# Two-layer modulated residual network with attention, gated mixing, recurrence and feed-forward blocks

A Trainium2 kernel in Tile, and a series of changes to it. Each change is traced through the code, then its result is given.

The kernel keeps the residual stream `hT` in SBUF and runs, for each layer, an `ffn`, a mixer and a second `ffn`, with the `ffn` and `out_proj` products built in `mm3` from three matmuls on high and low parts. Most weights arrive through `wraw` into four rotating raw slots, `wsplit` cuts those of these products into the two parts, and results collect in two PSUM pools, `mm` and `aux`, of four banks each. From round 4 of layer 0 on, the modulation vectors `modT` are computed in the background: `fill` advances `mod_round_dve`, which scales weight rows on VectorE in eight steps a round, sums over partitions on TensorE and adds the bias. `mvec` runs any outstanding rounds that it needs before it returns its eight columns. Semaphores are generated from the order in which the code touches each tile, so a read is ordered only behind writes that the code issued before it.

## The inputs

The reference program's inputs, by name, type and shape:

~~~text
x: float32 [1, 256, 1024]
c: float32 [1, 1024]
ctx: float32 [1, 256, 1024]
c_ctx: float32 [1024]
mod_w: float32 [2, 1024, 9216]
mod_b: float32 [2, 9216]
norm_g: float32 [2, 3, 1024]
ffn_w13: float32 [2, 2, 1024, 5632]
ffn_w2: float32 [2, 2, 2816, 1024]
ab_w_in: float32 [1, 1024, 1792]
ab_gate_norm_g: float32 [1, 512]
ab_spatial_w: float32 [1, 8, 128, 128]
ab_spatial_b: float32 [1, 8, 128]
ab_q_norm_g: float32 [1, 64]
ab_k_norm_g: float32 [1, 64]
ab_w_out: float32 [1, 1024, 1024]
ml_w_in: float32 [1, 1024, 3104]
ml_conv_w: float32 [1, 3, 1024]
ml_gate_b: float32 [1, 32]
ml_out_norm_g: float32 [1, 1024]
ml_w_out: float32 [1, 1024, 1024]
final_norm_g: float32 [1024]
~~~

## The kernel

This version passes the check below. Parts that the changes do not touch are left out, as marked.

~~~python
from contextlib import ExitStack
import concourse.bass as bass
import concourse.tile as tile
from concourse import mybir
from concourse.masks import make_identity
from concourse._compat import with_exitstack
F32 = mybir.dt.float32
F32R = mybir.dt.float32r
AF = mybir.ActivationFunctionType
ALU = mybir.AluOpType
AX = mybir.AxisListType
PSUM = bass.MemoryType.PSUM
P = 128
D = 1024
KD = D // P
T = 512
HT = 256
FH = 2816
KF = FH // P
EPS = 1e-6
HD = 64
LEAD = 60
F13 = 4
F2 = 4
G13 = 3
G2 = 3.5
H13 = 3
H2 = 3.5
GROUPS = (((4, 6), (6, 10), (10, 18)), ((0, 4), (4, 6), (6, 18)))
MAXG = 12
FINK = 15
RAWPOKES = (8, 16)
OGS = {6: 2, 7: 2, 8: 2, 9: 0}
OGN = 1
POKES = (1, 3)
# ... lines 36 to 63 left out
):
# ... lines 65 to 69 left out
    const = ctx.enter_context(tc.tile_pool(name="const", bufs=1))
    zp = ctx.enter_context(tc.tile_pool(name="zp", bufs=1))
    rawp = ctx.enter_context(tc.tile_pool(name="rawp", bufs=4))
    whp = ctx.enter_context(tc.tile_pool(name="whp", bufs=4))
    tmp = ctx.enter_context(tc.tile_pool(name="tmp", bufs=2))
    mm = ctx.enter_context(tc.tile_pool(name="mm", bufs=4, space=PSUM))
    aux = ctx.enter_context(tc.tile_pool(name="aux", bufs=4, space=PSUM))
    def bank(name="ps"):
        return mm.tile([P, 512], F32, tag="mm", name=name)
    def abank(name="pa"):
        return aux.tile([P, 512], F32, tag="aux", name=name)
    def wraw(src, k0, nk, c0, ncol, p=None):
        raw = (p or rawp).tile([P, 2048], F32, tag="raw", name="raw", bufs=7 if p else 4)
        v = raw[:, : nk * ncol].rearrange("p (k c) -> p k c", c=ncol)
        nc.sync.dma_start(
            out=v,
            in_=src[k0 * P : (k0 + nk) * P, c0 : c0 + ncol].rearrange("(k p) c -> p k c", p=P),
        )
        return v
    def wsplit(view, a, b):
        hi_t = whp.tile([P, 1024], F32R, tag="whi", name="whi")
        lo_t = whp.tile([P, 1024], F32R, tag="wlo", name="wlo")
        hi = hi_t[:, : a * b].rearrange("p (a b) -> p a b", b=b)
        lo = lo_t[:, : a * b].rearrange("p (a b) -> p a b", b=b)
        act.copy(hi, view)
        dve.tensor_tensor(lo, view, hi.bitcast(F32), op=ALU.subtract)
        return hi, lo
    def mm3(ps, ah, al, bh, bl, start, stop):
        pe.matmul(ps, ah, bh, start=start, stop=False)
        pe.matmul(ps, ah, bl, start=False, stop=False)
        pe.matmul(ps, al, bh, start=False, stop=stop)
    def tr(out_ps, in_sb, n=P):
        pe.transpose(out_ps, in_sb, ident[:n, :n])
    def rstd_of(dst, src, scale):
        n = dst.shape[-1]
        dve.tensor_scalar(dst, src, scale, EPS, op0=ALU.mult, op1=ALU.add)
        pool.tensor_tensor(dst, dst, mhalf[: dst.shape[0], :n], op=ALU.pow)
    ident = const.tile([P, P], F32, name="ident")
    make_identity(nc, ident)
    ones = const.tile([P, P], F32, name="ones")
    dve.memset(ones, 1.0)
    onehot = const.tile([P, MAXG + 31], F32, name="onehot")
    dve.memset(onehot, 0.0)
    dve.memset(onehot[:, MAXG - 1 : MAXG], 1.0)
    mhalf = const.tile([P, 16], F32, name="mhalf")
    dve.memset(mhalf, -0.5)
    xstack = ctx.enter_context(ExitStack())
    xin = xstack.enter_context(tc.tile_pool(name="xin", bufs=4))
    xts = []
    for t in range(4):
        src = x[0] if t < 2 else cx[0]
        xt = xin.tile([P, D], F32, tag="xt", name="xt")
        nc.sync.dma_start(out=xt, in_=src[(t % 2) * P : (t % 2 + 1) * P, :])
        xts.append(xt)
    rows = tmp.tile([100, P], F32, tag="rows", name="rows", bufs=1)
    nc.sync.dma_start(out=rows[0:8], in_=c.rearrange("o (r p) -> (o r) p", p=P))
    nc.sync.dma_start(out=rows[8:16], in_=c_ctx.rearrange("(r p) -> r p", p=P))
    nc.sync.dma_start(out=rows[16:64], in_=norm_g.rearrange("l i (r p) -> (l i r) p", p=P))
    nc.sync.dma_start(out=rows[64:72], in_=fin_g.rearrange("(r p) -> r p", p=P))
    nc.sync.dma_start(out=rows[72:96], in_=conv_w[0].rearrange("j (r p) -> (j r) p", p=P))
    nc.sync.dma_start(out=rows[96:100], in_=gate_g[0].rearrange("(r p) -> r p", p=P))
    cols_ps = abank("cols_ps")
    tr(cols_ps[:, :100], rows, 100)
    cols = const.tile([P, 100], F32, name="cols")
    dve.tensor_copy(cols, cols_ps[:, :100])
    s_st = const.tile([P, KD, 32], F32, name="s_st")
# ... lines 136 to 142 left out
    modb = const.tile([P, 2, 72], F32, name="modb")
    for l in range(2):
        br = xin.tile([72, P], F32, tag="brows", name="brows", bufs=2)
# ... lines 146 to 149 left out
    modT = [const.tile([P, 72, 2], F32, name=f"modT{l}") for l in range(2)]
    def mod_load(l, r, p=None):
        return wraw(mod_w[l], 0, KD, r * 256, 256, p)
    def mod_round(l, r, raw):
        ps = abank("mod_ps")
        for i in range(4):
            for j in range(4):
                kh, blk = j // 2, j % 2
                pe.matmul(
                    ps[32 * j : 32 * (j + 1), :P],
                    s_st[:, kh * 4 + i, :],
                    raw[:, kh * 4 + i, blk * P : (blk + 1) * P],
                    start=(i == 0),
                    stop=(i == 3),
                    tile_position=(0, 32 * j),
                )
        sb = tmp.tile([P, P], F32, tag="mod_sb", name="mod_sb", bufs=1)
        act.copy(sb, ps[:, :P])
        pt = abank("modT_ps")
        tr(pt[:, :P], sb)
        part = tmp.tile([P, 2, 2], F32, tag="mod_part", name="mod_part")
        pv = pt[:, :P].rearrange("p (k b c) -> p k b c", k=2, b=2)[:, :, :, 0:2]
        bb = modb[:, l, 2 * r : 2 * r + 2].unsqueeze(2).to_broadcast([P, 2, 2])
        dve.tensor_tensor(part, pv[:, 0], bb, op=ALU.add)
        dve.tensor_tensor(modT[l][:, 2 * r : 2 * r + 2, :], pv[:, 1], part, op=ALU.add)
    filler = []
    group = {}
    current = [None]
    turn = [None]
    hidp = [None]
    until = [(1, 17)]
    def mod_round_dve(l, r, hp):
        acc = hp.tile([P, 2, 512], F32, tag="mod_acc", name="mod_acc", bufs=1)
        for kh in range(2):
            raw = wraw(mod_w[l], 4 * kh, 4, r * 512, 512)
            for k in range(4):
                for v in range(2):
                    s1 = s_st[:, 4 * kh + k, v : v + 1]
                    if kh == 0 and k == 0:
                        dve.tensor_scalar(acc[:, v], raw[:, k], s1, None, op0=ALU.mult)
                    else:
                        dve.scalar_tensor_tensor(acc[:, v], raw[:, k], s1, acc[:, v], op0=ALU.mult, op1=ALU.add)
                yield
        r0, n = next((a, b - a) for a, b in GROUPS[l] if a <= r < b)
        m = r - r0
        if m == 0:
            group["ps"] = abank("mod_ps")
        ps = group["ps"]
        for j in range(4):
            v, hf = j // 2, j % 2
            pe.matmul(
                ps[32 * j : 32 * (j + 1), :256],
                onehot[:, MAXG - 1 - m : MAXG + 31 - m],
                acc[:, v, hf * 256 : (hf + 1) * 256],
                start=(m == 0),
                stop=(m == n - 1),
                tile_position=(0, 32 * j),
            )
        if m < n - 1:
            return
        sb = tmp.tile([P, T], F32, tag="sil", name="mod_sb2", bufs=3)
        act.copy(sb[:, :256], ps[:, :256])
        pt = abank("modT_ps")
        for b in range(2):
            tr(pt[:, b * P : (b + 1) * P], sb[:, b * P : (b + 1) * P])
        for v in range(2):
            o = slice(4 * r0, 4 * (r0 + n))
            dve.tensor_tensor(
                modT[l][:, o, v].rearrange("p (i h b) -> p i h b", h=2, b=2),
                pt[:, :256].rearrange("p (b v h i) -> p v i h b", b=2, v=2, h=2)[:, v, :n],
                modb[:, l, o].rearrange("p (i h b) -> p i h b", h=2, b=2),
                op=ALU.add,
            )
    def fill(n=1, more=True):
        for _ in range(n):
            while True:
                if current[0] is None:
                    if not filler or filler[0] > until[0]:
                        return
                    turn[0] = filler.pop(0)
                    current[0] = mod_round_dve(*turn[0], hidp[0])
                with tc.high_priority(offset=LEAD):
                    done = next(current[0], "end") == "end"
                if done:
                    current[0] = None
                    if n == 1 and not more:
                        return
                    continue
                break
    def mvec(l, v):
        end = next((b for a, b in GROUPS[l] if a <= 2 * v + 1 < b), 0) - 1
        while current[0] is not None or filler:
            nxt_round = turn[0] if current[0] is not None else filler[0]
            if nxt_round > (l, end):
                break
            fill(1)
        return modT[l][:, v * 8 : (v + 1) * 8, :]
    def new_z(n=T):
        return tuple(zp.tile([P, KD, T + 2], F32R, tag=tag, name=tag)[:, :, :n] for tag in ("zhi", "zlo"))
    def stats_from(acc, half):
        part, last = acc["sum"], acc["last"][half]
        st = abank("st_ps")
        for t in range(2):
            c0 = half * HT + t * P
            pe.matmul(st[:, t : t + 1], part[:, c0 : c0 + P], ones[:, 0:1], start=True, stop=False)
            pe.matmul(st[:, t : t + 1], last[:, t * P : (t + 1) * P], ones[:, 0:1], start=False, stop=True)
        return st[:, 0:2]
    pend = []
    def poke():
        if pend:
            pend.pop(0)()
    def settle():
        while pend:
            poke()
    def rstd(ssq):
        rs = tmp.tile([P, 2], F32, tag="rs", name="rs")
        rstd_of(rs, ssq, 1.0 / D)
        return rs
    def spread(rs):
        bc = abank("bc_ps")
        for t in range(2):
            dg = tmp.tile([P, P], F32, tag="diag", name="diag")
            dve.tensor_scalar(dg, ident, rs[:, t : t + 1], None, op0=ALU.mult)
            pe.matmul(bc[:, t * P : (t + 1) * P], ones, dg, start=True, stop=True)
        return bc
    def norm_z(l, i, half, bc, A, ks, z):
        B = mvec(l, 3 * i)
        sl = slice(half * HT, (half + 1) * HT)
        for k in ks:
            t = tmp.tile([P, HT], F32, tag="nt", name="nt", bufs=3)
            dve.scalar_tensor_tensor(
                t, hT[:, k, sl], A[:, k, half : half + 1], bc[:, :HT], op0=ALU.mult, op1=ALU.mult
            )
            act.activation(z[0][:, k, sl], t, AF.Identity, bias=B[:, k, half : half + 1])
            dve.scalar_tensor_tensor(
                z[1][:, k, sl],
                t,
                B[:, k, half : half + 1],
                z[0][:, k, sl].bitcast(F32),
                op0=ALU.add,
                op1=ALU.subtract,
            )
    def norm_A(A, l, i, ks):
        n = ks.stop - ks.start
        dve.scalar_tensor_tensor(
            A[:, ks],
            mvec(l, 3 * i + 1)[:, ks],
            1.0,
            ng[:, l, i, ks].unsqueeze(2).to_broadcast([P, n, 2]),
            op0=ALU.add,
            op1=ALU.mult,
        )
    def new_A(l, i):
        A = tmp.tile([P, KD, 2], F32, tag="normA", name="normA")
        norm_A(A, l, i, slice(0, KD))
        return A
    def resid(acc, d, ps, c0, n, gate):
        for half in range(2):
            a, b = max(c0, half * HT), min(c0 + n, (half + 1) * HT)
            if a >= b:
                continue
            dve.scalar_tensor_tensor(
                hT[:, d, a:b],
                ps[:, a - c0 : b - c0],
                gate[:, d, half : half + 1],
                hT[:, d, a:b],
                op0=ALU.mult,
                op1=ALU.add,
            )
        part = acc["sum"]
        if d == 0:
            act.activation(part[:, c0 : c0 + n], hT[:, d, c0 : c0 + n], AF.Square)
        elif d < KD - 1:
            sq = tmp.tile([P, T], F32, tag="sil", name="sq", bufs=3)
            act.activation(sq[:, :n], hT[:, d, c0 : c0 + n], AF.Square)
            dve.tensor_tensor(part[:, c0 : c0 + n], part[:, c0 : c0 + n], sq[:, :n], op=ALU.add)
        else:
            sq = tmp.tile([P, HT], F32, tag="sil", name="sqlast", bufs=3)
            act.activation(sq[:, :n], hT[:, d, c0 : c0 + n], AF.Square)
            acc["last"][c0 // HT] = sq
    def new_acc():
        return {"sum": tmp.tile([P, T], F32, tag="acc", name="acc", bufs=1), "last": {}}
    class Next:
        def __init__(self, l, i, halves=2):
            self.l, self.i, self.halves = l, i, halves
            self.z = None
        def prep(self):
            if self.z is None:
                self.z = new_z(T if self.halves == 2 else T + 2)
                self.A = new_A(self.l, self.i)
        def feature(self, d):
            if self.halves == 2:
                return
            if self.z is None:
                self.prep()
                B = mvec(self.l, 3 * self.i)[:, :, 0:1].to_broadcast([P, KD, 2])
                act.copy(self.z[0][:, :, T : T + 2], B)
                dve.tensor_tensor(
                    self.z[1][:, :, T : T + 2], B, self.z[0][:, :, T : T + 2].bitcast(F32), op=ALU.subtract
                )
            t = tmp.tile([P, HT], F32, tag="nt", name="nt", bufs=3)
            dve.tensor_scalar(t, hT[:, d, :HT], self.A[:, d, 0:1], None, op0=ALU.mult)
            act.copy(self.z[0][:, d, HT:T], t)
            dve.tensor_tensor(self.z[1][:, d, HT:T], t, self.z[0][:, d, HT:T].bitcast(F32), op=ALU.subtract)
        def half(self, acc, half):
            if half >= self.halves:
                return
            self.prep()
            got = {}
            def stats():
                got["rs"] = rstd(stats_from(acc, half))
            def scale():
                bc = spread(got["rs"])
                if self.halves == 1:
                    self.bc = hidp[0].tile([P, HT], F32, name="bcs")
                    act.copy(self.bc, bc[:, :HT])
                norm_z(self.l, self.i, half, bc, self.A, range(KD), self.z)
            pend.extend([stats, scale])
    class Final:
        def __init__(self):
            self.hg = None
            self.ps = {}
        def feature(self, d):
            if self.hg is None:
                self.hg = zp.tile([P, KD, T + 2], F32, tag="zhi", name="hg")
                self.ot = zp.tile([P, KD, T + 2], F32, tag="zlo", name="ot")
            dve.tensor_scalar(self.hg[:, d, :HT], hT[:, d, :HT], fing[:, d : d + 1], None, op0=ALU.mult)
        def turn(self, hf):
            for t in range(2):
                pt = abank("out_ps")
                for j in range(4):
                    tr(pt[:, j * P : (j + 1) * P], self.hg[:, hf * 4 + j, t * P : (t + 1) * P])
                self.ps[hf, t] = pt
        def finish(self, acc):
            rs = rstd(stats_from(acc, 0))
            self.turn(1)
            for hf in range(2):
                for t in range(2):
                    o = self.ot[:, hf * 2 + t, :512]
                    if t == 0:
                        act.activation(o, self.ps[hf, t], AF.Copy, scale=rs[:, t : t + 1])
                    else:
                        dve.tensor_scalar(o, self.ps[hf, t], rs[:, t : t + 1], None, op0=ALU.mult)
                    nc.sync.dma_start(out=out[0, t * P : (t + 1) * P, hf * 512 : (hf + 1) * 512], in_=o)
    def ffn(l, i, z, N, parts, nxt, fill13=0, fill2=0, first=None, raw=None, final=None):
        acc = new_acc()
        nf = [0.0]
        def tick(n):
            nf[0] += n
            while nf[0] >= 1.0:
                nf[0] -= 1.0
                fill(1)
        with tc.tile_pool(name=f"hid{l}{i}", bufs=1) as hp:
            hidp[0] = hp
            hh = hp.tile([P, KF, N], F32R, name="hh")
            hl = hp.tile([P, KF, N], F32R, name="hl")
            def hidden(f, pg, pu):
                sil = tmp.tile([P, T], F32, tag="sil", name="sil", bufs=3)
                act.activation(sil[:, :N], pg[:, :N], AF.Silu)
                dve.tensor_tensor(sil[:, :N], sil[:, :N], pu[:, :N], op=ALU.mult)
                act.copy(hh[:, f], sil[:, :N])
                dve.tensor_tensor(hl[:, f], sil[:, :N], hh[:, f].bitcast(F32), op=ALU.subtract)
            def hidden_raw(f, pg, pu):
                col = hp.tile([P, 2], F32, tag="col", name="col", bufs=2)
                gu = hp.tile([P, 2, HT], F32, tag="gu", name="gu", bufs=2)
                for n, ps in enumerate((pg, pu)):
                    dve.tensor_copy(col[:, n : n + 1], ps[:, HT : HT + 1])
                    dve.tensor_tensor(gu[:, n], ps[:, :HT], raw.bc, op=ALU.mult)
                sil = tmp.tile([P, T], F32, tag="sil", name="sil", bufs=3)
                act.activation(sil[:, :HT], gu[:, 0], AF.Silu, bias=col[:, 0:1])
                dve.scalar_tensor_tensor(sil[:, :HT], gu[:, 1], col[:, 1:2], sil[:, :HT], op0=ALU.add, op1=ALU.mult)
                act.copy(hh[:, f], sil[:, :HT])
                dve.tensor_tensor(hl[:, f], sil[:, :HT], hh[:, f].bitcast(F32), op=ALU.subtract)
            for cc in range(KF // 2):
                if cc == 0 and first is not None:
                    for j in range(2):
                        hidden(j, first[0][2 * j], first[0][2 * j + 1])
                    continue
                if cc == 1 and first is not None:
                    rg, ru = first[1]
                    hidden(2, first[0][4], first[0][5])
                else:
                    rg = wraw(w13[l, i], 0, KD, cc * 256, 256)
                    ru = wraw(w13[l, i], 0, KD, FH + cc * 256, 256)
                if cc == 0:
                    ws = [wsplit(r[:, :, j * P : (j + 1) * P], KD, P) for j in range(2) for r in (rg, ru)]
                    pss = [bank() for _ in range(4)]
                    if raw is not None:
                        order = [(a, k) for k in range(6) for a in (0, 1)]
                        order += [(a, k) for a in (0, 1) for k in (6, 7)]
                        order += [(a, k) for a in (2, 3) for k in range(KD)]
                        for n, (a, k) in enumerate(order):
                            if n in RAWPOKES:
                                poke()
                            mm3(
# ... lines 445 to 449 left out
                        continue
                    for n, (c0, c1) in enumerate(parts):
                        ko = KD if n < len(parts) - 1 else KD // 2
                        order = [(a, k) for k in range(ko) for a in range(4)]
                        order += [(a, k) for a in range(4) for k in range(ko, KD)]
                        if n == len(parts) - 1:
                            settle()
                        for a, k in order:
                            if a == 0 and k in POKES:
                                poke()
                            mm3(
# ... lines 461 to 465 left out
                else:
                    for j in range(2):
                        if cc == 1 and j == 0 and first is not None:
                            continue
                        pss = []
                        for r in (rg, ru):
                            wh, wl = wsplit(r[:, :, j * P : (j + 1) * P], KD, P)
                            ps = abank("ps") if raw is not None and cc == 1 else bank()
                            for k in range(KD):
                                mm3(ps[:, :N], wh[:, k], wl[:, k], z[0][:, k, :N], z[1][:, k, :N], k == 0, k == KD - 1)
                            pss.append(ps)
                        hidden(cc * 2 + j, *pss)
                        tick(fill13)
            gate = tmp.tile([P, KD, 2], F32, tag="gate", name="gate")
            dve.tensor_scalar(gate, mvec(l, 2 + 6 * i), 0.5, None, op0=ALU.mult)
            for dp in range(KD // 2):
                last = dp == KD // 2 - 1
                for half, (c0, c1) in enumerate([(0, HT), (HT, T)] if last and N == T else [(0, N)]):
                    pss = [bank() for _ in range(2)]
                    for k0, nk in ((0, 8), (8, 7), (15, 7)):
                        if final is not None and last and k0 == FINK:
                            final.turn(0)
                        r = wraw(w2[l, i], k0, nk, dp * 256, 256)
                        for j in range(2):
                            wh, wl = wsplit(r[:, :, j * P : (j + 1) * P], nk, P)
                            for k in range(nk):
                                kk = k0 + k
                                if half == 1 and j == 0 and kk in (2, 6):
                                    poke()
                                mm3(
                                    pss[j][:, c0:c1], wh[:, k], wl[:, k],
                                    hh[:, kk, c0:c1], hl[:, kk, c0:c1], kk == 0, kk == KF - 1,
                                )
                        if not last:
                            tick(fill2)
                        elif half == 0 and k0 == 0:
                            while current[0] is not None or (until[0] == (0, 17) and filler and filler[0] <= until[0]):
                                fill(1, more=False)
                    for j in range(2):
                        resid(acc, dp * 2 + j, pss[j][:, c0:c1], c0, c1 - c0, gate)
                        if final is not None:
                            final.feature(dp * 2 + j)
                    if last and nxt is not None:
                        nxt.half(acc, half)
            if final is not None:
                final.finish(acc)
    def fm_weights(src, c0):
        r = wraw(src, 0, KD, c0, 256)
        return [wsplit(r[:, :, j * P : (j + 1) * P], KD, P) for j in range(2)]
    def fm_body(ws, z, N, consume, between=None):
        for j in range(2):
            wh, wl = ws[j]
            ps = bank()
            for k in range(KD):
                mm3(ps[:, :N], wh[:, k], wl[:, k], z[0][:, k, :N], z[1][:, k, :N], k == 0, k == KD - 1)
                if k == 3 and N == T:
                    yield
                if k == 3 and between is not None:
                    between()
            consume(j, ps[:, :N])
            yield
    def tm_weights(src, c0):
        r = wraw(src, 0, KD, c0, 256)
        return [wsplit(r[:, 4 * s : 4 * s + 4, :], 4, 256) for s in range(2)]
    def tm_tile(ws, t, z, consume, between=None):
        ps = bank()
        o = ps[:, :256]
        sl = slice(t * P, (t + 1) * P)
# ... lines 534 to 542 left out
    def tm_body(ws, z, consume):
        for t in range(4):
            tm_tile(ws, t, z, consume)
            yield
    def stream(chunks):
        ws = chunks[0][0]()
        for n, (_, body) in enumerate(chunks):
            here = ws
            if n + 1 < len(chunks):
                ws = chunks[n + 1][0]()
            yield from body(here)
    def out_proj(load, korder, zh, zl, N, gate, nxt):
        acc = new_acc()
        for q in range(2):
            ws = []
            for dp in range(2):
                r = load(2 * q + dp)
                ws += [wsplit(r[:, :, j * P : (j + 1) * P], KD, P) for j in range(2)]
            for half, (c0, c1) in enumerate([(0, HT), (HT, T)] if N == T else [(0, N)]):
                pss = {}
                ko = (6 if N == T else 6) if q == 0 and half == 0 else 0
                def step(a, k):
                    if a not in pss:
                        pss[a] = (bank if a < 2 or N < T or ko == 0 else abank)()[:, : c1 - c0]
                    mm3(
                        pss[a], ws[a][0][:, k], ws[a][1][:, k],
                        zh[:, k, c0:c1], zl[:, k, c0:c1], k == korder[0], k == korder[-1],
                    )
                early = [(a, k) for k in korder[:ko] for a in range(4)]
                if N == T:
                    early.sort(key=lambda s: s[0] // 2)
# ... lines 574 to 577 left out
                for a in range(4):
                    for kn, k in enumerate(korder[ko:]):
                        if half == 1 and a == 0 and kn in (2, 6):
                            poke()
                        step(a, k)
                    resid(acc, q * 4 + a, pss[a], c0, c1 - c0, gate)
                    if q == 1:
                        for d in (a, 4 + a):
                            nxt.feature(d)
                if q == 1:
                    nxt.half(acc, half)
    def even_mixer(l, z, em, nxt):
        W = ab_w_in[0]
        rt = em.tile([P, 2, 2, HD], F32, name="rt")
        nc.sync.dma_start(out=rt, in_=rope_t.rearrange("(t p) a d -> p t a d", p=P))
        gb = em.tile([P, 2, HD], F32, name="gb")
        nc.sync.dma_start(out=gb[:, 0, :], in_=q_g[0].partition_broadcast(P))
        nc.sync.dma_start(out=gb[:, 1, :], in_=k_g[0].partition_broadcast(P))
        tabC = em.tile([P, 2, 2, HD], F32, name="tabC")
        tabS = em.tile([P, 2, 2, HD], F32, name="tabS")
# ... lines 598 to 605 left out
        kst = em.tile([P, 2, 2, T], F32R, name="kst")
        qst = {}
        lo64, hi64 = slice(0, 64), slice(64, 128)
        va = em.tile([P, 4, P], F32, name="va")
        cath = em.tile([P, KD, T], F32R, name="cath")
        catl = em.tile([P, KD, T], F32R, name="catl")
        qs = [em.tile([P, 512], F32, tag="qs", name=f"qs{t}", bufs=4) for t in range(4)]
        rsq = em.tile([P, 4, 8], F32, name="rsq")
        def ssq_rstd(ps, nh, dst, scale):
            n = nh * HD
            sq = em.tile([P, 256], F32, tag="qsq", name="qsq", bufs=2)
            act.activation(sq[:, :n], ps, AF.Square)
            dve.tensor_reduce(dst, sq[:, :n].rearrange("p (h d) -> p h d", d=HD), axis=AX.X, op=ALU.add)
            k = 1.0 / (scale * scale)
            dve.tensor_scalar(dst, dst, k / HD, k * EPS, op0=ALU.mult, op1=ALU.add)
            pool.tensor_tensor(dst, dst, mhalf[:, :nh], op=ALU.pow)
        def rope_g(t, ps, nh, which, dst):
# ... lines 623 to 627 left out
            s3 = tmp.tile([P, HT], F32, tag="nt", name="qs3", bufs=3)
# ... lines 629 to 640 left out
        def use_q(w):
            def f(t, ps):
                rope_g(t, ps, 4, 0, qs[t].rearrange("p (i w d) -> p i w d", w=2, d=HD)[:, :, w])
                ssq_rstd(ps, 4, rsq[:, t, 4 * w : 4 * w + 4], 0.125)
            return f
        def q_transpose(t):
            qst[t] = em.tile([P, 4, 2, P], F32R, tag="qst", name="qst", bufs=2)
# ... lines 648 to 655 left out
        def k_transpose(t):
            pt = abank("kT_ps")
            for w in range(2):
                tr(pt[:, w * P : (w + 1) * P], kss[t][:, w * P : (w + 1) * P])
            sl = slice(t * P, (t + 1) * P)
            p3 = pt[:, : 2 * P].rearrange("p (w t) -> p w t", w=2)
            act.copy(kst[:, :, 0, sl], p3)
            dve.tensor_tensor(kst[:, :, 1, sl], p3, kst[:, :, 0, sl].bitcast(F32), op=ALU.subtract)
        def use_kv(t, ps):
            act.copy(va[:, t], ps[:, P : 2 * P])
            ks = em.tile([P, 2 * P], F32, tag="ks", name="ks", bufs=3)
            kt = tmp.tile([P, HT], F32, tag="nt", name="kt", bufs=3)[:, :P]
            rs = em.tile([P, 8], F32, tag="qrs", name="krs", bufs=3)
# ... lines 669 to 699 left out
        bbc = em.tile([P, 4, P], F32, name="bbc")
# ... lines 701 to 705 left out
        wsT = em.tile([P, 8, P], F32, name="wsT")
        for g2 in range(2):
            wr = tmp.tile([P, T], F32, tag="sil", name="wr", bufs=3).rearrange("p (g s) -> p g s", g=4)
# ... lines 709 to 713 left out
        vn = [em.tile([P, 512], F32, tag="qs", name=f"vn{t}", bufs=4) for t in range(4)]
        us = {}
        def gelu2(dst, ps, n):
            w = tmp.tile([P, T], F32, tag="sil", name="gl", bufs=3)[:, :n]
            act.activation(w, ps, AF.Square)
            pool.tensor_scalar(w, w, 0.044715, 1.0, op0=ALU.mult, op1=ALU.add)
            dve.tensor_tensor(w, w, ps, op=ALU.mult)
            act.activation(w, w, AF.Tanh, scale=0.7978845608028654)
            dve.scalar_tensor_tensor(dst, w, 1.0, ps, op0=ALU.add, op1=ALU.mult)
        def use_v(cv):
            def f(t, ps):
                vt = em.tile([P, 256], F32, tag="vt", name="vt", bufs=2)
                gelu2(vt, ps, 256)
                sq = em.tile([P, 256], F32, tag="qsq", name="vsq", bufs=2)
                act.activation(sq, vt, AF.Square)
                rs = em.tile([P, 8], F32, tag="qrs", name="vrs", bufs=3)
# ... lines 730 to 739 left out
        def gate_pair(i):
# ... lines 741 to 751 left out
            at = tmp.tile([P, T], F32, tag="sil", name="at", bufs=3)
# ... lines 753 to 763 left out
        def v_part(cv):
            return (lambda: tm_weights(W, 512 + cv * 256)) if cv else (lambda: wv0), lambda ws: tm_body(ws, z, use_v(cv))
        def u_part(cv):
            us[cv] = em.tile([P, 2, T], F32, tag="u", name="u", bufs=1)
            def use_u(j, ps):
                gelu2(us[cv][:, j], ps, T)
                gate_pair(2 * cv + j)
            return (lambda: fm_weights(W, cv * 256)), lambda ws: fm_body(ws, z, T, use_u)
        def gmlp():
            return stream([v_part(0), u_part(0), v_part(1), u_part(1)])
        units = [(t, p) for t in range(4) for p in range(4)]
        st = {}
        def keys(t):
            return (0, 4) if t < 2 else (2, 2)
        def att_score(n):
# ... lines 779 to 793 left out
            mx = em.tile([P, 2], F32, tag="mx", name="mx", bufs=3)
            sm = em.tile([P, 2], F32, tag="sm", name="sm", bufs=3)
            prs = []
            for w in range(2):
# ... lines 798 to 800 left out
                pr = em.tile([P, 512], F32, tag="pr", name="pr", bufs=4)
# ... lines 802 to 809 left out
        def att_transpose(n):
# ... lines 811 to 813 left out
            for w in range(2):
# ... lines 815 to 817 left out
                pT = em.tile([P, 512], F32, tag="pT", name="pT", bufs=3)
# ... lines 819 to 848 left out
        def wout(dp):
            raw = rawp.tile([P, 2048], F32, tag="raw", name="raw")
# ... lines 851 to 874 left out
    def odd_mixer(l, z, om, nxt):
        W = ml_w_in[0]
        VW = ML_V + 2
        def conv_silu(j, ps, N, dst):
            y = om.tile([P, T], F32, tag="gt", name="cy", bufs=7)
# ... lines 880 to 889 left out
        qT = om.tile([P, 4, HT], F32, name="qT")
# ... lines 891 to 896 left out
        gw = rawp.tile([P, 2048], F32, tag="raw", name="gw")
        gwv = gw[:, :1024].rearrange("p (k c) -> p k c", c=P)
        pool.memset(gwv, 0.0)
        gbias = om.tile([P, 1], F32, name="gbias")
# ... lines 901 to 913 left out
        G = om.tile([P, T], F32, tag="gt", name="G", bufs=7)
        act.activation(G, gps, AF.Identity, bias=gbias)
        selp = om.tile([P, 2, 8, 64], F32R, name="selp")
        selh = om.tile([P, 64], F32R, name="selh")
# ... lines 918 to 923 left out
        mask = om.tile([P, 2, P], F32, name="mask")
# ... lines 925 to 928 left out
        ab = om.tile([P, T], F32, tag="gt", name="ab", bufs=7)
        dve.scalar_tensor_tensor(ab[fr], G[fr], -1.0, G[fr], op0=ALU.mult, op1=ALU.max)
        act.activation(ab[fr], ab[fr], AF.Exp, scale=-1.0)
        uu = om.tile([P, T], F32, tag="gt", name="uu", bufs=7)
        dve.tensor_scalar(uu[fr], ab[fr], 1.0, None, op0=ALU.add)
        ln = om.tile([P, T], F32, tag="gt", name="ln", bufs=7)
# ... lines 935 to 938 left out
        LI = om.tile([64, T], F32, tag="gt", name="LI", bufs=7)
        LF = om.tile([64, T], F32, tag="gt", name="LF", bufs=7)
        def reorder(dst, src, rd, rs):
            for s in range(2):
                o = dst[rd : rd + 32, s * HT : (s + 1) * HT]
                a, b = (1 - s) * HT, (2 - s) * HT
                if rd % 64 == 0:
                    dve.tensor_copy(o, src[rs : rs + 32, a:b])
                else:
                    dve.tensor_copy(o, src[rs : rs + 32, a:b][:, ::-1])
# ... lines 949 to 952 left out
        bcum = om.tile([64, T], F32, tag="gt", name="bcum", bufs=7)
# ... lines 954 to 958 left out
        M = om.tile([64, T], F32, tag="gt", name="M", bufs=7)
        mst = om.tile([64, 4], F32, name="mst")
# ... lines 961 to 969 left out
        NM = om.tile([64, T], F32, tag="gt", name="NM", bufs=7)
        dve.tensor_scalar(NM, M, -1.0, None, op0=ALU.mult)
        aN = om.tile([64, 2], F32, name="aN")
        ep = om.tile([64, T], F32, tag="gt", name="ep", bufs=7)
        aj = om.tile([64, HT], F32, name="aj")
# ... lines 975 to 982 left out
        fl = om.tile([64, HT], F32, name="fl")
        dve.tensor_tensor(fl, NM[:, HT:T], bcum[:, HT:T], op=ALU.subtract)
        act.activation(fl, fl, AF.Exp)
        pk = om.tile([P, T], F32, tag="gt", name="pk", bufs=7)
# ... lines 987 to 990 left out
        pkl = om.tile([64, 3, HT], F32, name="pkl")
# ... lines 992 to 994 left out
        nms = om.tile([P, 2, HT], F32R, name="nms")
        act.copy(nms[0:64], pkl[:, 1:3])
        dve.tensor_tensor(nms[64:128], pkl[:, 1:3], nms[0:64].bitcast(F32), op=ALU.subtract)
        def sel(d, p):
            return selp[:, d, 2 * p : 2 * p + 2, :].rearrange("r h c -> r (h c)")
        tokc = om.tile([P, 4, P], F32, name="tokc")
        tokf = om.tile([P, 2, 64], F32, name="tokf")
        adec = om.tile([P, 8, 2], F32, name="adec")
        ogT = om.tile([P, 8], F32, name="ogT")
        og = tmp.tile([8, P], F32, tag="rows", name="og", bufs=1)
# ... lines 1005 to 1021 left out
        kT = om.tile([P, 4, T], F32, name="kT")
        def k_part(ck):
            return (lambda: fm_weights(W, 512 + ck * 256)), lambda ws: fm_body(
                ws, z, T, lambda j, ps: conv_silu(4 + ck * 2 + j, ps, T, kT[:, ck * 2 + j])
            )
        vs, sgs = {}, {}
        def v_part(p):
            def body(ws):
                vs[p] = om.tile([P, 4, 2, VW], F32, tag="v", name="v", bufs=2)
                pool.memset(vs[p][:, :, :, ML_V:VW], 1.0)
                return tm_body(
                    ws, z, lambda t, ps: act.copy(vs[p][:, t, :, 0:ML_V], ps.rearrange("p (h e) -> p h e", e=ML_V))
                )
            return (lambda: tm_weights(W, 1024 + p * 256)), body
        def o_part(p):
            def body(ws):
                sgs[p] = om.tile([P, 2, HT], F32, tag="sg", name="sg", bufs=4)
                def use_o(j, ps):
                    act.activation(sgs[p][:, j], ps, AF.Sigmoid)
                    dve.tensor_scalar(sgs[p][:, j], sgs[p][:, j], ogT[:, 2 * p + j : 2 * p + j + 1], None, op0=ALU.mult)
                return fm_body(ws, z, HT, use_o)
            return (lambda: fm_weights(W, 2048 + p * 256)), body
        def kvo():
            return stream([k_part(0), k_part(1), v_part(0)] + [o_part(p) for p in range(4)] + [v_part(p) for p in range(1, 4)])
        seq = ((2, 3, 0), (3, 2, 1))
        Cs, qas = {}, {}
        def states(p):
# ... lines 1049 to 1051 left out
            ek = om.tile([P, 6, P], F32, tag="ek", name="ek", bufs=2)
# ... lines 1053 to 1062 left out
            C = om.tile([P, 2, 2, VW], F32, tag="Cst", name="Cst", bufs=2)
# ... lines 1064 to 1086 left out
            qas[p] = om.tile([P, 2, HT], F32, tag="qa", name="qa", bufs=2)
# ... lines 1088 to 1095 left out
        rh = om.tile([P, 8, HT], F32R, name="rh")
        rl = om.tile([P, 8, HT], F32R, name="rl")
        wts, hss = {}, {}
        def weights(h):
# ... lines 1100 to 1114 left out
            wt = om.tile([P, 512], F32, tag="gt", name="wt", bufs=7)
# ... lines 1116 to 1127 left out
        def combine(h):
            p, w = h // 2, h % 2
            hp = slice(64 * w, 64 * w + 64)
            hs = om.tile([P, 2, ML_V], F32, tag="hs", name="hs", bufs=3)
            ss = om.tile([P, 2], F32, tag="ss", name="ss", bufs=3)
            for t in range(2):
# ... lines 1134 to 1143 left out
                dn = om.tile([P, 2], F32, tag="dn", name="dn", bufs=4)
# ... lines 1145 to 1150 left out
                sq = om.tile([P, ML_V], F32, tag="osq", name="osq", bufs=1)
# ... lines 1152 to 1156 left out
        def readout(h):
            pt = abank("hT_ps")
            for t in range(2):
                tr(pt[:, t * P : (t + 1) * P], hss[h][:, t])
            rr = om.tile([P, HT], F32, tag="gt", name="rr", bufs=7)
            dve.tensor_tensor(rr, pt[:, :HT], sgs[h // 2][:, h % 2], op=ALU.mult)
            act.copy(rh[:, h], rr)
            dve.tensor_tensor(rl[:, h], rr, rh[:, h].bitcast(F32), op=ALU.subtract)
        g = kvo()
        def run(n):
            for _ in range(n):
                next(g, None)
# ... lines 1169 to 1197 left out
    hT = const.tile([P, KD, T], F32, name="hT")
    stat = const.tile([P, 4], F32, name="stat")
    pre = [(v * 4 + g) for g in range(4) for v in (1, 0)]
    raws = {}
    for t in range(4):
        xt = xts[t]
        sq = xin.tile([P, D], F32, tag="raw", name="sq", bufs=7)
# ... lines 1205 to 1215 left out
    A = tmp.tile([P, KD, 2], F32, tag="normA", name="normA")
    bcs = []
    for half in range(2):
        b = xin.tile([P, HT], F32, tag="bc", name="bc", bufs=2)
# ... lines 1220 to 1223 left out
    wraws = [rawp.tile([P, 2048], F32, tag="raw", name="raw0", bufs=4).rearrange("p (k c) -> p k c", c=256) for _ in wcol]
    first = [bank() for _ in range(4)] + [abank() for _ in range(2)]
    wsp = []
    for a in range(6):
        wp, nb = (whp, 4) if a < 4 else (xin, 2)
        wsp.append(
            [
                wp.tile([P, 1024], F32R, tag=tg, name=tg, bufs=nb).rearrange("p (k c) -> p k c", c=P)
# ... lines 1232 to 1234 left out
    def load_w(i, ks, cs):
        nc.sync.dma_start(
            out=wraws[i][:, ks, cs],
            in_=w13[0, 0][ks.start * P : ks.stop * P, wcol[i] + cs.start : wcol[i] + cs.stop].rearrange("(k p) c -> p k c", p=P),
        )
    def step(a, k):
        mm3(first[a], wsp[a][0][:, k], wsp[a][1][:, k], z[0][:, k], z[1][:, k], k == 0, k == KD - 1)
    def mod_part(g):
# ... lines 1243 to 1249 left out
        for k in range(2 * g, 2 * g + 2):
            for half in range(2):
                norm_z(0, 0, half, bcs[half], A, range(k, k + 1), z)
        for a, (i, o) in enumerate(where):
            src = wraws[i][:, ks, o : o + P]
# ... lines 1255 to 1257 left out
    for g in range(4):
        if g < 3:
            mod_part(g + 1)
        order = [(a, k) for k in (2 * g, 2 * g + 1) for a in range(6)] if g < 3 else [(a, k) for a in range(6) for k in (6, 7)]
        for a, k in order:
            step(a, k)
    for i in (2, 3):
        load_w(i, slice(0, KD), slice(P, 256))
    first = (first, wraws[2:])
    xstack.close()
    HALVES = [(0, HT), (HT, T)]
    filler.extend([(0, r) for r in range(4, 18)] + [(1, r) for r in range(18)])
    nxt = Next(0, 1)
    until[0] = (0, 17)
    ffn(0, 0, z, T, [(0, T)], nxt, fill13=F13, fill2=F2, first=first)
    z = nxt.z
    nxt = Next(0, 2)
    with tc.tile_pool(name="em", bufs=1) as em:
        even_mixer(0, z, em, nxt)
    z = nxt.z
    nxt = Next(1, 0)
    until[0] = (1, 17)
    ffn(0, 1, z, T, HALVES, nxt, fill13=G13, fill2=G2)
    z = nxt.z
    nxt = Next(1, 1)
    until[0] = (1, 17)
    ffn(1, 0, z, T, HALVES, nxt, fill13=H13, fill2=H2)
    z = nxt.z
    nxt = Next(1, 2, 1)
    with tc.tile_pool(name="om", bufs=1) as om:
        odd_mixer(1, z, om, nxt)
    ffn(1, 1, nxt.z, HT, [(0, HT)], None, raw=nxt, final=Final())
ML_V = 128
def _rope_tables():
    import numpy as np
    axis = HD // 2
    inv = (10000.0 ** (-np.arange(0, axis, 2, dtype=np.float32) / np.float32(axis))).astype(np.float32)
    tok = np.arange(HT)
    row, col = (tok // 64).astype(np.float32), (tok % 64).astype(np.float32)
    ar, ac = row[:, None] * inv, col[:, None] * inv
    tab = np.zeros((HT, 2, HD), np.float32)
    tab[:, 0] = np.concatenate([np.cos(ar), np.cos(ar), np.cos(ac), np.cos(ac)], axis=1)
    tab[:, 1] = np.concatenate([-np.sin(ar), np.sin(ar), -np.sin(ac), np.sin(ac)], axis=1)
    return tab
_INS = [
# ... lines 1303 to 1306 left out
_OUTS = [((1, 256, 1024), "float32")]
def kernel(**inputs):
    import numpy as _np
    import concourse.bacc as _bacc
    import concourse.tile as _tile
# ... lines 1312 to 1317 left out
    for name, a in vals.items():
        arrays[f"in_{name}_dram"] = a
        args.append(nc.dram_tensor(f"in_{name}_dram", a.shape, _mybir.dt.from_np(a.dtype), kind="ExternalInput").ap())
    for i, (shape, dtype) in enumerate(_OUTS):
        dt = _mybir.dt.from_np(_np.dtype(dtype))
        args.append(nc.dram_tensor(f"out_{i}_dram", shape, dt, kind="ExternalOutput").ap())
# ... lines 1324 to 1328 left out
~~~

## The check

Each version is built for the chip and then run in the instruction-level simulator with its race detector on. The run must end, and the outputs must be finite and agree with the reference within bounds. A version can fail by a data race (a PSUM bank conflict among them), a semaphore race, a deadlock, NaN or inf, wrong values, a read of memory that it has not written, or a refusal by the build. The simulator fills memory that was never written with NaN and refuses most reads of bytes that still belong to an earlier tile. Tile gives a tile its slot at its first write; tiles of one tag take their slots in the order in which the code first writes them, while other ready work may be reordered; a deadlock over slots is found when the kernel is built.

## Change 1, to the kernel above

~~~diff
--- before.py
+++ after.py
@@ -108,9 +108,6 @@
     make_identity(nc, ident)
     ones = const.tile([P, P], F32, name="ones")
     dve.memset(ones, 1.0)
-    onehot = const.tile([P, MAXG + 31], F32, name="onehot")
-    dve.memset(onehot, 0.0)
-    dve.memset(onehot[:, MAXG - 1 : MAXG], 1.0)
     mhalf = const.tile([P, 16], F32, name="mhalf")
     dve.memset(mhalf, -0.5)
     xstack = ctx.enter_context(ExitStack())
@@ -173,11 +170,9 @@
         dve.tensor_tensor(part, pv[:, 0], bb, op=ALU.add)
         dve.tensor_tensor(modT[l][:, 2 * r : 2 * r + 2, :], pv[:, 1], part, op=ALU.add)
     filler = []
-    group = {}
     current = [None]
     turn = [None]
     hidp = [None]
-    until = [(1, 17)]
     def mod_round_dve(l, r, hp):
         acc = hp.tile([P, 2, 512], F32, tag="mod_acc", name="mod_acc", bufs=1)
         for kh in range(2):
@@ -190,41 +185,33 @@
                     else:
                         dve.scalar_tensor_tensor(acc[:, v], raw[:, k], s1, acc[:, v], op0=ALU.mult, op1=ALU.add)
                 yield
-        r0, n = next((a, b - a) for a, b in GROUPS[l] if a <= r < b)
-        m = r - r0
-        if m == 0:
-            group["ps"] = abank("mod_ps")
-        ps = group["ps"]
+        ps = abank("mod_ps")
         for j in range(4):
             v, hf = j // 2, j % 2
             pe.matmul(
                 ps[32 * j : 32 * (j + 1), :256],
-                onehot[:, MAXG - 1 - m : MAXG + 31 - m],
+                ones[:, 0:32],
                 acc[:, v, hf * 256 : (hf + 1) * 256],
-                start=(m == 0),
-                stop=(m == n - 1),
+                start=True,
+                stop=True,
                 tile_position=(0, 32 * j),
             )
-        if m < n - 1:
-            return
         sb = tmp.tile([P, T], F32, tag="sil", name="mod_sb2", bufs=3)
         act.copy(sb[:, :256], ps[:, :256])
         pt = abank("modT_ps")
         for b in range(2):
             tr(pt[:, b * P : (b + 1) * P], sb[:, b * P : (b + 1) * P])
-        for v in range(2):
-            o = slice(4 * r0, 4 * (r0 + n))
-            dve.tensor_tensor(
-                modT[l][:, o, v].rearrange("p (i h b) -> p i h b", h=2, b=2),
-                pt[:, :256].rearrange("p (b v h i) -> p v i h b", b=2, v=2, h=2)[:, v, :n],
-                modb[:, l, o].rearrange("p (i h b) -> p i h b", h=2, b=2),
-                op=ALU.add,
-            )
+        dve.tensor_tensor(
+            modT[l][:, 4 * r : 4 * r + 4, :].rearrange("p (h b) v -> p h b v", h=2),
+            pt[:, :256].rearrange("p (b v h c) -> p h b v c", b=2, v=2, h=2)[:, :, :, :, 0],
+            modb[:, l, 4 * r : 4 * r + 4].rearrange("p (h b) -> p h b", h=2).unsqueeze(3).to_broadcast([P, 2, 2, 2]),
+            op=ALU.add,
+        )
     def fill(n=1, more=True):
         for _ in range(n):
             while True:
                 if current[0] is None:
-                    if not filler or filler[0] > until[0]:
+                    if not filler:
                         return
                     turn[0] = filler.pop(0)
                     current[0] = mod_round_dve(*turn[0], hidp[0])
@@ -237,10 +224,9 @@
                     continue
                 break
     def mvec(l, v):
-        end = next((b for a, b in GROUPS[l] if a <= 2 * v + 1 < b), 0) - 1
         while current[0] is not None or filler:
             nxt_round = turn[0] if current[0] is not None else filler[0]
-            if nxt_round > (l, end):
+            if nxt_round > (l, v * 2 + 1):
                 break
             fill(1)
         return modT[l][:, v * 8 : (v + 1) * 8, :]
@@ -499,7 +485,7 @@
                         if not last:
                             tick(fill2)
                         elif half == 0 and k0 == 0:
-                            while current[0] is not None or (until[0] == (0, 17) and filler and filler[0] <= until[0]):
+                            while current[0] is not None:
                                 fill(1, more=False)
                     for j in range(2):
                         resid(acc, dp * 2 + j, pss[j][:, c0:c1], c0, c1 - c0, gate)
@@ -1268,20 +1254,17 @@
     HALVES = [(0, HT), (HT, T)]
     filler.extend([(0, r) for r in range(4, 18)] + [(1, r) for r in range(18)])
     nxt = Next(0, 1)
-    until[0] = (0, 17)
-    ffn(0, 0, z, T, [(0, T)], nxt, fill13=F13, fill2=F2, first=first)
+    ffn(0, 0, z, T, [(0, T)], nxt, fill13=3.5, fill2=4, first=first)
     z = nxt.z
     nxt = Next(0, 2)
     with tc.tile_pool(name="em", bufs=1) as em:
         even_mixer(0, z, em, nxt)
     z = nxt.z
     nxt = Next(1, 0)
-    until[0] = (1, 17)
-    ffn(0, 1, z, T, HALVES, nxt, fill13=G13, fill2=G2)
+    ffn(0, 1, z, T, HALVES, nxt, fill13=3, fill2=3.5)
     z = nxt.z
     nxt = Next(1, 1)
-    until[0] = (1, 17)
-    ffn(1, 0, z, T, HALVES, nxt, fill13=H13, fill2=H2)
+    ffn(1, 0, z, T, HALVES, nxt, fill13=3, fill2=3.5)
     z = nxt.z
     nxt = Next(1, 2, 1)
     with tc.tile_pool(name="om", bufs=1) as om:
~~~

The change reduces each modulation round in `mod_round_dve` with `ones` into its own aux bank, writes its four `modT` columns at once, and drops `onehot`, `GROUPS` and the `until` limit on `fill`. Two things are to be checked: whether the `pt` view read at `c` = 0 lines up with the `modT` and `modb` views, and whether `mvec` returns only columns whose rounds have finished.

Matmul `j` fills rows 32`j` to 32`j` + 31 of `ps`, with `v` = `j // 2` and `hf` = `j % 2`, and `ones` makes those 32 rows equal. Transposing block `b` sends row 64v + 32h + c to `pt` column 128b + 64v + 32h + c, the order of `"p (b v h c) -> p h b v c"`. `modT` and `modb` are indexed 4r + 2h + b, which is weight column 512r + 256h + 128b. So `c` = 0 meets the right slot.

`mvec(l, v)` returns columns 8v to 8v + 7, from rounds 2v and 2v + 1, and `turn[0]` names a round until its generator ends. A round has eight yields. The first `ffn` makes 19 ticks of 3.5 and nine of 4: 102 fills, covering rounds 4 to 15 and six steps of 16, which `while current[0] is not None:` completes. `Next(0, 2)` needs only rounds 12 to 15, so nothing starts in a closed pool. The next two `ffn` calls give at least 91 fills each against 19 × 8 = 152 remaining steps, so layer 1 is complete before `odd_mixer`.

Verdict: it passes the check.

Result: the version passed the check.

## Change 2, on top of change 1

~~~diff
--- before.py
+++ after.py
@@ -20,15 +20,6 @@
 EPS = 1e-6
 HD = 64
 LEAD = 60
-F13 = 4
-F2 = 4
-G13 = 3
-G2 = 3.5
-H13 = 3
-H2 = 3.5
-GROUPS = (((4, 6), (6, 10), (10, 18)), ((0, 4), (4, 6), (6, 18)))
-MAXG = 12
-FINK = 15
 RAWPOKES = (8, 16)
 OGS = {6: 2, 7: 2, 8: 2, 9: 0}
 OGN = 1
@@ -351,33 +342,7 @@
                     act.copy(self.bc, bc[:, :HT])
                 norm_z(self.l, self.i, half, bc, self.A, range(KD), self.z)
             pend.extend([stats, scale])
-    class Final:
-        def __init__(self):
-            self.hg = None
-            self.ps = {}
-        def feature(self, d):
-            if self.hg is None:
-                self.hg = zp.tile([P, KD, T + 2], F32, tag="zhi", name="hg")
-                self.ot = zp.tile([P, KD, T + 2], F32, tag="zlo", name="ot")
-            dve.tensor_scalar(self.hg[:, d, :HT], hT[:, d, :HT], fing[:, d : d + 1], None, op0=ALU.mult)
-        def turn(self, hf):
-            for t in range(2):
-                pt = abank("out_ps")
-                for j in range(4):
-                    tr(pt[:, j * P : (j + 1) * P], self.hg[:, hf * 4 + j, t * P : (t + 1) * P])
-                self.ps[hf, t] = pt
-        def finish(self, acc):
-            rs = rstd(stats_from(acc, 0))
-            self.turn(1)
-            for hf in range(2):
-                for t in range(2):
-                    o = self.ot[:, hf * 2 + t, :512]
-                    if t == 0:
-                        act.activation(o, self.ps[hf, t], AF.Copy, scale=rs[:, t : t + 1])
-                    else:
-                        dve.tensor_scalar(o, self.ps[hf, t], rs[:, t : t + 1], None, op0=ALU.mult)
-                    nc.sync.dma_start(out=out[0, t * P : (t + 1) * P, hf * 512 : (hf + 1) * 512], in_=o)
-    def ffn(l, i, z, N, parts, nxt, fill13=0, fill2=0, first=None, raw=None, final=None):
+    def ffn(l, i, z, N, parts, nxt, fill13=0, fill2=0, first=None, raw=None):
         acc = new_acc()
         nf = [0.0]
         def tick(n):
@@ -469,8 +434,6 @@
                 for half, (c0, c1) in enumerate([(0, HT), (HT, T)] if last and N == T else [(0, N)]):
                     pss = [bank() for _ in range(2)]
                     for k0, nk in ((0, 8), (8, 7), (15, 7)):
-                        if final is not None and last and k0 == FINK:
-                            final.turn(0)
                         r = wraw(w2[l, i], k0, nk, dp * 256, 256)
                         for j in range(2):
                             wh, wl = wsplit(r[:, :, j * P : (j + 1) * P], nk, P)
@@ -489,12 +452,9 @@
                                 fill(1, more=False)
                     for j in range(2):
                         resid(acc, dp * 2 + j, pss[j][:, c0:c1], c0, c1 - c0, gate)
-                        if final is not None:
-                            final.feature(dp * 2 + j)
                     if last and nxt is not None:
                         nxt.half(acc, half)
-            if final is not None:
-                final.finish(acc)
+        return acc
     def fm_weights(src, c0):
         r = wraw(src, 0, KD, c0, 256)
         return [wsplit(r[:, :, j * P : (j + 1) * P], KD, P) for j in range(2)]
@@ -1269,7 +1229,22 @@
     nxt = Next(1, 2, 1)
     with tc.tile_pool(name="om", bufs=1) as om:
         odd_mixer(1, z, om, nxt)
-    ffn(1, 1, nxt.z, HT, [(0, HT)], None, raw=nxt, final=Final())
+    acc = ffn(1, 1, nxt.z, HT, [(0, HT)], None, raw=nxt)
+    ssq = stats_from(acc, 0)
+    rs = tmp.tile([P, 2], F32, tag="rs", name="rs_fin")
+    rstd_of(rs, ssq, 1.0 / D)
+    with tc.tile_pool(name="fin", bufs=1) as fin:
+        hg = fin.tile([P, KD, HT], F32, name="hg")
+        for k in range(KD):
+            dve.tensor_scalar(hg[:, k], hT[:, k, :HT], fing[:, k : k + 1], None, op0=ALU.mult)
+        for t in range(2):
+            ot = fin.tile([P, D], F32, tag="ot", name="ot", bufs=2)
+            for hf in range(2):
+                pt = abank("out_ps")
+                for j in range(4):
+                    tr(pt[:, j * P : (j + 1) * P], hg[:, hf * 4 + j, t * P : (t + 1) * P])
+                act.activation(ot[:, hf * 512 : (hf + 1) * 512], pt, AF.Copy, scale=rs[:, t : t + 1])
+            nc.sync.dma_start(out=out[0, t * P : (t + 1) * P, :], in_=ot)
 ML_V = 128
 def _rope_tables():
     import numpy as np
~~~

The change removes the `Final` class and does the closing norm, transposes and stores after `ffn` returns `acc`, with `hg` and `ot` in a new `fin` pool. Two things are to be checked: whether the tiles in `acc["sum"]` and `acc["last"]` still hold their slots when `stats_from` reads them, and whether both halves of each `ot` are written from the right `out_ps` bank before its store.

`acc["sum"]` comes from `tmp` under tag `acc`, and `acc["last"][0]` is `sqlast` under tag `sil` with three slots. `tmp` stays open until the kernel ends, whereas the pool that this `ffn` closes before `return acc` is `hid11`. `sqlast` is written by `resid` at `d` = 7, the final call of the `dp` loop. `nxt` is `None` and both fill rates default to 0, so no `sil` or `acc` tile is written between that and `stats_from`. With `N` = 256 there is one half, and columns 0 to 255 of `part` hold features 0 to 6. Both tiles are intact.

`hg[:, k]` is written for all eight `k` before the transposes. For each `t` and `hf`, four transposes fill columns 0 to 511 of a fresh `out_ps` bank, and one `act.activation` copies it to `ot[:, hf * 512 : (hf + 1) * 512]`, scaled by token column `rs[:, t : t + 1]`. Two halves make 1024 columns, and the store reads `ot` after both. `ot` has two slots for two tiles. The five aux requests, `st_ps` and four `out_ps`, share four slots, and the last can take that of `st_ps`, whose only reader, in `rstd_of`, comes before it in the code.

Verdict: it passes the check.

Result: the version passed the check.

## Change 3, to the kernel above

~~~diff
--- before.py
+++ after.py
@@ -20,12 +20,6 @@
 EPS = 1e-6
 HD = 64
 LEAD = 60
-F13 = 4
-F2 = 4
-G13 = 3
-G2 = 3.5
-H13 = 3
-H2 = 3.5
 GROUPS = (((4, 6), (6, 10), (10, 18)), ((0, 4), (4, 6), (6, 18)))
 MAXG = 12
 FINK = 15
@@ -177,7 +171,6 @@
     current = [None]
     turn = [None]
     hidp = [None]
-    until = [(1, 17)]
     def mod_round_dve(l, r, hp):
         acc = hp.tile([P, 2, 512], F32, tag="mod_acc", name="mod_acc", bufs=1)
         for kh in range(2):
@@ -224,7 +217,7 @@
         for _ in range(n):
             while True:
                 if current[0] is None:
-                    if not filler or filler[0] > until[0]:
+                    if not filler:
                         return
                     turn[0] = filler.pop(0)
                     current[0] = mod_round_dve(*turn[0], hidp[0])
@@ -237,10 +230,9 @@
                     continue
                 break
     def mvec(l, v):
-        end = next((b for a, b in GROUPS[l] if a <= 2 * v + 1 < b), 0) - 1
         while current[0] is not None or filler:
             nxt_round = turn[0] if current[0] is not None else filler[0]
-            if nxt_round > (l, end):
+            if nxt_round > (l, v * 2 + 1):
                 break
             fill(1)
         return modT[l][:, v * 8 : (v + 1) * 8, :]
@@ -499,7 +491,7 @@
                         if not last:
                             tick(fill2)
                         elif half == 0 and k0 == 0:
-                            while current[0] is not None or (until[0] == (0, 17) and filler and filler[0] <= until[0]):
+                            while current[0] is not None:
                                 fill(1, more=False)
                     for j in range(2):
                         resid(acc, dp * 2 + j, pss[j][:, c0:c1], c0, c1 - c0, gate)
@@ -1268,20 +1260,17 @@
     HALVES = [(0, HT), (HT, T)]
     filler.extend([(0, r) for r in range(4, 18)] + [(1, r) for r in range(18)])
     nxt = Next(0, 1)
-    until[0] = (0, 17)
-    ffn(0, 0, z, T, [(0, T)], nxt, fill13=F13, fill2=F2, first=first)
+    ffn(0, 0, z, T, [(0, T)], nxt, fill13=3.5, fill2=4, first=first)
     z = nxt.z
     nxt = Next(0, 2)
     with tc.tile_pool(name="em", bufs=1) as em:
         even_mixer(0, z, em, nxt)
     z = nxt.z
     nxt = Next(1, 0)
-    until[0] = (1, 17)
-    ffn(0, 1, z, T, HALVES, nxt, fill13=G13, fill2=G2)
+    ffn(0, 1, z, T, HALVES, nxt, fill13=3, fill2=3.5)
     z = nxt.z
     nxt = Next(1, 1)
-    until[0] = (1, 17)
-    ffn(1, 0, z, T, HALVES, nxt, fill13=H13, fill2=H2)
+    ffn(1, 0, z, T, HALVES, nxt, fill13=3, fill2=3.5)
     z = nxt.z
     nxt = Next(1, 2, 1)
     with tc.tile_pool(name="om", bufs=1) as om:
~~~

The change drops the `until` limit on `fill`, lowers the first fill rate to 3.5, and makes `mvec` drain to round `v * 2 + 1` instead of its group's end, while rounds still accumulate by group. Two things are to be checked: whether every `modT` column that `mvec` returns has been written by then, and whether `group["ps"]` keeps its aux slot from a group's first round to its last.

Each round yields eight times, so it costs eight fills. In the first `ffn` the chunk loop ticks once at `cc` = 1 and twice at each of `cc` = 2 to 10: 19 × 3.5 gives 66 fills. Three `dp` passes add nine ticks of 4, or 36. These 102 fills cover rounds 4 to 15 and six steps of round 16; `while current[0] is not None:` finishes 16 and stops with `filler[0]` at (0, 17).

Rounds 10 to 17 are one group, and `if m < n - 1:` returns before the write for every round except 17. Columns 40 to 71 of `modT[0]` are therefore unwritten when `even_mixer` runs. `z = nxt.z` after it needs `prep`, whose `new_A` calls `mvec(0, 7)`. There (0, 17) > (0, 15) holds, so the loop breaks at once and columns 56 to 63 are handed out with no write before them. Any `v` from 5 to 7 breaks likewise.

`group["ps"]` itself stays allotted until its last reader, the `act.copy` of round 17, so its rows survive. The read of `modT[0]` meets memory that nothing has written yet.

Verdict: it reads memory that it has not written, or goes out of bounds.

Result: the version read memory that it had not written, or went out of bounds.

~~~text
RuntimeError: Attempt to read data for sbuf tensor modT0_125 (id: 20) accessed memory that's uninitialized
~~~

## Change 4, to the kernel above

~~~diff
--- before.py
+++ after.py
@@ -199,14 +199,12 @@
             v, hf = j // 2, j % 2
             pe.matmul(
                 ps[32 * j : 32 * (j + 1), :256],
-                onehot[:, MAXG - 1 - m : MAXG + 31 - m],
+                ones[:, 0:32],
                 acc[:, v, hf * 256 : (hf + 1) * 256],
-                start=(m == 0),
-                stop=(m == n - 1),
+                start=True,
+                stop=True,
                 tile_position=(0, 32 * j),
             )
-        if m < n - 1:
-            return
         sb = tmp.tile([P, T], F32, tag="sil", name="mod_sb2", bufs=3)
         act.copy(sb[:, :256], ps[:, :256])
         pt = abank("modT_ps")
~~~

The change makes every round in `mod_round_dve` reduce with `ones` as a complete accumulation and continue to the copy and the group-wide write of `modT`. Two things are to be checked: whether each round's columns of `modT` finally hold that round's own sums, and whether `group["ps"]` can be overwritten by each later round only after `act.copy` has read the earlier one.

`ones[:, 0:32]` puts the present round's sum into all 32 rows of each quadrant, and `start=True` discards what earlier rounds left. The code then goes on every round to `o = slice(4 * r0, 4 * (r0 + n))`, while the `pt` view takes rows 0 to `n` - 1 as if row `i` belonged to round `r0` + `i`. All those rows are alike, so each round writes its own sums over all 4`n` columns of its group.

Rounds are popped in ascending order and the overlapping writes keep that order, so the last round survives. In group (4, 6), columns 16 to 19 should hold round 4 but hold the sums of round 5. In (6, 10), round 9 fills columns 24 to 39. `mvec` drains to the group's end, so `gate`, `norm_A` and `norm_z` read written but wrong columns.

`act.copy(sb[:, :256], ps[:, :256])` reads the bank before the next round's matmuls are issued to it, and that write after read is tracked, so the second place holds. The network runs to its end with finite numbers from wrong gates, shifts and scales.

Verdict: it gives wrong values.

Result: the version gave wrong values.

~~~text
output 0 (1, 256, 1024): relative error 9.861e-01 (under 2e-2 is asked for); farthest at (0, 138, 802): -3.67073130607605 for 5.208252906799316
~~~

## Change 5, to the kernel above

~~~diff
--- before.py
+++ after.py
@@ -199,27 +199,23 @@
             v, hf = j // 2, j % 2
             pe.matmul(
                 ps[32 * j : 32 * (j + 1), :256],
-                onehot[:, MAXG - 1 - m : MAXG + 31 - m],
+                ones[:, 0:32],
                 acc[:, v, hf * 256 : (hf + 1) * 256],
-                start=(m == 0),
-                stop=(m == n - 1),
+                start=True,
+                stop=True,
                 tile_position=(0, 32 * j),
             )
-        if m < n - 1:
-            return
         sb = tmp.tile([P, T], F32, tag="sil", name="mod_sb2", bufs=3)
         act.copy(sb[:, :256], ps[:, :256])
         pt = abank("modT_ps")
         for b in range(2):
             tr(pt[:, b * P : (b + 1) * P], sb[:, b * P : (b + 1) * P])
-        for v in range(2):
-            o = slice(4 * r0, 4 * (r0 + n))
-            dve.tensor_tensor(
-                modT[l][:, o, v].rearrange("p (i h b) -> p i h b", h=2, b=2),
-                pt[:, :256].rearrange("p (b v h i) -> p v i h b", b=2, v=2, h=2)[:, v, :n],
-                modb[:, l, o].rearrange("p (i h b) -> p i h b", h=2, b=2),
-                op=ALU.add,
-            )
+        dve.tensor_tensor(
+            modT[l][:, 4 * r : 4 * r + 4, :].rearrange("p (h b) v -> p h b v", h=2),
+            pt[:, :256].rearrange("p (b v h c) -> p h b v c", b=2, v=2, h=2)[:, :, :, :, 0],
+            modb[:, l, 4 * r : 4 * r + 4].rearrange("p (h b) -> p h b", h=2).unsqueeze(3).to_broadcast([P, 2, 2, 2]),
+            op=ALU.add,
+        )
     def fill(n=1, more=True):
         for _ in range(n):
             while True:
~~~

The change makes every round reduce with `ones` as a complete accumulation and write only its own four `modT` columns, with `group["ps"]` still taken once per group. Two things are to be checked: whether `group["ps"]` stays valid and correctly ordered when each round of a group rewrites and rereads it, and whether the `pt` view at `c` = 0 matches the `modT` and `modb` layouts.

`group["ps"] = abank("mod_ps")` runs only at `m` = 0, and the tile keeps its slot until the last round's `act.copy`. Each round writes `ps[32 * j : 32 * (j + 1), :256]` for four `j` with `start=True`. The Trainium skill's page "PSUM — Partial Sum Buffer" says such a matmul clears the written-bits of its bank only in the quadrants it writes and then overwrites, so the four do not disturb each other and nothing older is added. `act.copy` moves the sums to a new `sb`; the next round's matmuls, issued later to the same tile, must wait for that read. A group holds one aux bank of four, and each round's `pt` takes another.

Row 64v + 32h + c of block `b` lands in `pt` column 128b + 64v + 32h + c, as `"p (b v h c) -> p h b v c"` states, and all 32 values of `c` are equal. `modT` and `modb` use 4r + 2h + b for the same weight block. `mvec` still drains to the group's end, which is round 2v + 1 or a later one, so every returned column is written.

Verdict: it passes the check.

Result: the version passed the check.

## Change 6, on top of change 5

~~~diff
--- before.py
+++ after.py
@@ -199,12 +199,14 @@
             v, hf = j // 2, j % 2
             pe.matmul(
                 ps[32 * j : 32 * (j + 1), :256],
-                ones[:, 0:32],
+                onehot[:, MAXG - 1 - m : MAXG + 31 - m],
                 acc[:, v, hf * 256 : (hf + 1) * 256],
-                start=True,
-                stop=True,
+                start=(m == 0),
+                stop=(m == n - 1),
                 tile_position=(0, 32 * j),
             )
+        if m < n - 1:
+            return
         sb = tmp.tile([P, T], F32, tag="sil", name="mod_sb2", bufs=3)
         act.copy(sb[:, :256], ps[:, :256])
         pt = abank("modT_ps")
@@ -220,7 +222,7 @@
         for _ in range(n):
             while True:
                 if current[0] is None:
-                    if not filler or filler[0] > until[0]:
+                    if not filler:
                         return
                     turn[0] = filler.pop(0)
                     current[0] = mod_round_dve(*turn[0], hidp[0])
~~~

The change restores the `onehot` accumulation over a group, with a return before its last round, keeps the write of four `modT` columns from `c` = 0, and drops the `until` test in `fill`. Two things are to be checked: whether every round of a group gets its own sums into `modT`, and whether `group["ps"]` keeps its slot across groups with the `until` test gone.

The `onehot` slice puts round `m`'s sums in row `m`, and `if m < n - 1:` returns for every round but the group's last. Only that round writes, and it writes `modT[l][:, 4 * r : 4 * r + 4, :]`. In group (4, 6) that is round 5 and columns 20 to 23; columns 16 to 19 belong to round 4, which returned, and have no writer. After the chunk loop's 19 × 4 = 76 fills both rounds have ended, so `mvec(0, 2)` starts nothing, and `dve.tensor_scalar(gate, mvec(l, 2 + 6 * i), 0.5, None, op0=ALU.mult)` reads columns 16 to 23. Half of that read was never written.

A second fault lies in `c` = 0: row 0 carries the group's first round, so columns 20 to 23 hold round 4's sums. It could show only in the outputs, while the unwritten read comes first, in the first `ffn`.

Dropping the `until` test starts nothing early there: 76 + 9 × 4 = 112 fills are exactly 14 × 8 steps, and `fill(1, more=False)` then ends round 17 and returns. Each `group["ps"]` is replaced only after its group's `act.copy`, so its slot holds.

Verdict: it reads memory that it has not written, or goes out of bounds.

Result: the version read memory that it had not written, or went out of bounds.

~~~text
RuntimeError: Attempt to read data for sbuf tensor modT0_125 (id: 20) accessed memory that's partially uninitialized
~~~
